# A change to a kernel

A Trainium2 kernel in Tile. Each change is traced through the code before it is run; then its result is given, and at the end why.

## The inputs

From the reference program:

~~~python
D_MODEL = 1024
BATCH = 1
SEQ = 512
DEPTH = 1
POOL_WINDOWS = (2, 4, 8, 16)
POOL_GROUPS = len(POOL_WINDOWS)
POOL_WIDTH = D_MODEL // 2
POOL_GW = POOL_WIDTH // POOL_GROUPS
N_HEADS = 16
HEAD_DIM = 64
N_KV_GROUPS = 2
HPG = N_HEADS // N_KV_GROUPS
NSA_WIDTH = N_HEADS * HEAD_DIM
KV_WIDTH = N_KV_GROUPS * HEAD_DIM
CMP_LEN = 32
CMP_STRIDE = 16
CMP_HIDDEN = 256
SEL_BLOCK = 64
N_SEL = 16
WINDOW = 512
Q_BLOCK = 64
SEL_BONUS = 1e4
NEG_INF = -1e30
ROPE_THETA = 10000.0
D_FF = 4 * D_MODEL
RMS_EPS = 1e-6
IN_SIZES = (POOL_WIDTH, NSA_WIDTH, KV_WIDTH, KV_WIDTH, KV_WIDTH, KV_WIDTH, KV_WIDTH, KV_WIDTH, 3 * N_HEADS, 2 * D_MODEL)
N_IN = sum(IN_SIZES)
IN_SPLITS = tuple(int(v) for v in np.cumsum(IN_SIZES)[:-1])
kernel_name = 'hybrid_pool_nsa_gated_trunk'
_drawn_inputs = setup_inputs
def setup_inputs(seed: int = 0) -> dict:
    key = jax.random.key(seed)
    ks = jax.random.split(key, 20)
    f32 = jnp.float32
    def nrm(k, shape, fan_in):
        return jax.random.normal(k, shape, f32) * (fan_in ** -0.5)
    return {
        'x': jax.random.normal(ks[0], (BATCH, SEQ, D_MODEL), f32),
        'norm_mix': 1.0 + 0.05 * jax.random.normal(ks[1], (DEPTH, D_MODEL), f32),
        'w_in': nrm(ks[2], (DEPTH, D_MODEL, N_IN), D_MODEL),
        'w_pool': nrm(ks[3], (DEPTH, POOL_GROUPS, POOL_GW, POOL_GW), POOL_GW),
        'pool_scale': 1.0 + 0.1 * jax.random.normal(ks[4], (DEPTH, POOL_WIDTH), f32),
        'pe_k': 0.1 * jax.random.normal(ks[5], (DEPTH, CMP_LEN, HEAD_DIM), f32),
        'pe_v': 0.1 * jax.random.normal(ks[6], (DEPTH, CMP_LEN, HEAD_DIM), f32),
        'w_ck1': nrm(ks[7], (DEPTH, CMP_LEN * HEAD_DIM, CMP_HIDDEN), CMP_LEN * HEAD_DIM),
        'w_ck2': nrm(ks[8], (DEPTH, CMP_HIDDEN, HEAD_DIM), CMP_HIDDEN),
        'w_cv1': nrm(ks[9], (DEPTH, CMP_LEN * HEAD_DIM, CMP_HIDDEN), CMP_LEN * HEAD_DIM),
        'w_cv2': nrm(ks[10], (DEPTH, CMP_HIDDEN, HEAD_DIM), CMP_HIDDEN),
        'w_proj_pool': nrm(ks[11], (DEPTH, POOL_WIDTH, D_MODEL), POOL_WIDTH),
        'w_proj_nsa': nrm(ks[12], (DEPTH, NSA_WIDTH, D_MODEL), NSA_WIDTH),
        'w_out': nrm(ks[13], (DEPTH, D_MODEL, D_MODEL), D_MODEL),
        'norm_mlp': 1.0 + 0.05 * jax.random.normal(ks[14], (DEPTH, D_MODEL), f32),
        'w_ff1': nrm(ks[15], (DEPTH, D_MODEL, D_FF), D_MODEL),
        'w_ff2': nrm(ks[16], (DEPTH, D_FF, D_MODEL), D_FF),
        'norm_final': 1.0 + 0.05 * jax.random.normal(ks[17], (D_MODEL,), f32),
    }
def setup_inputs(seed=0):
    import zlib
    import numpy as np
    out = dict(_drawn_inputs(seed))
    spreads = {}
    factors = {'pe_k': 8.0, 'pe_v': 3.605}
    for name, (base, spread) in spreads.items():
        noise = np.random.default_rng([zlib.crc32(name.encode()), seed]).standard_normal(out[name].shape)
        drawn = base * np.exp(spread * noise) if base else spread * noise
        out[name] = __import__('jax').numpy.asarray(drawn.astype(out[name].dtype))
    for name, factor in factors.items():
        out[name] = (out[name] * factor).astype(out[name].dtype)
    return out
~~~

## The kernel

This version passes the check below. Parts that the changes do not touch are left out, as marked.

~~~python
from collections import deque
from contextlib import ExitStack, nullcontext
import numpy as np
import concourse.bacc as bacc
import concourse.bass as bass
import concourse.tile as tile
from concourse import mybir
from concourse._compat import with_exitstack
from concourse.bass_utils import run_bass_kernel_spmd
from concourse.masks import make_identity
F32 = mybir.dt.float32
FR = mybir.dt.float32r
# ... lines 13 to 16 left out
S = 512
# ... lines 18 to 21 left out
NT = S // 128
S_BANKS, T_BANKS, F_BANKS = 3, 2, 2
LAG, PLAG = 4, 2
P_BUFS, PT_BUFS = 5, 3
# ... lines 26 to 51 left out
def trunk(ctx: ExitStack, tc: tile.TileContext, A, out):
    nc = tc.nc
    PE, ACT, DVE, POOL = nc.tensor, nc.scalar, nc.vector, nc.gpsimd
    PSUM = bass.MemoryType.PSUM
    def pool(name, **kw):
        return tc.tile_pool(name=name, bufs=1, reuse_waits="tile", **kw)
    x_d = A["x"].rearrange("b s d -> (b s) d")
# ... lines 59 to 61 left out
    w_pp, w_pn, w_o = A["w_proj_pool"][0], A["w_proj_nsa"][0], A["w_out"][0]
# ... lines 63 to 69 left out
    MA = cp.tile([128, 8, S], F32, name="MA")
    GB = cp.tile([128, 8, S], F32, name="GB")
    GBf = GB.rearrange("p j t -> p (j t)")
    WL, LD = [], []
    RAW = 4
# ... lines 75 to 81 left out
    def add_rows(key, w, r0, c0):
        add_w(key, [(w[r0:r0 + 256, c0:c0 + 512].rearrange("(k p) c -> p k c", p=128), 0)])
    def add_key(k):
# ... lines 85 to 87 left out
        elif k[:2] in ("wk", "wv"):
            w = A["w_c" + k[1] + "1"][0]
            add_w(k, [(w[512 * i:512 * i + 512, :].rearrange("(k p) c -> p k c", p=128), 0)])
        elif k[0] == "V":
            k0, k1 = ((0, 3), (3, 6), (6, 8))[i]
            wv = w_in[k0 * 128:k1 * 128, :].rearrange("(k p) c -> p k c", p=128)
            add_w(k, [(wv[:, :, 1920:2048], 0), (wv[:, :, 2176:2352], 128)])
        elif k == "wpool":
            add_w(k, [(w_pool.rearrange("g c d -> c g d"), 0)])
        elif k[:2] == "pp":
            add_w(k, [(w_pp[:, 256 * i:256 * i + 256].rearrange("(k p) c -> p k c", p=128), 0)])
        else:
            c0 = {"u": 0, "q": 512, "ga": 2352, "gb": 3376}[k[:-1]]
            add_cols(k, w_in, c0 + 128 * i)
    IN_COLS = {"ck": 1536, "cv": 1664, "ks": 1792, "kw": 2048}
    P1 = ("ck ks u0 wk0 wk1 u1 wk2 u2 kw wk3 cv V0 V1 V2 wv0 u3 wv1 q0 wv2 wpool ga0 ga1 wv3 ga2 q1 "
          "ga3 ga4 ga5 q2 ga6 ga7 pp0 pp1 pp2 pp3").split()
    FILL2 = "gb0 q3 q4 q5 gb1 gb2 q6 gb3 q7 gb4 gb5 gb6 gb7".split()
    for k in P1 + FILL2:
# ... lines 107 to 123 stand in the diff
            "(k p) c -> p k c", p=128) for i in range(2) for j in range(2)}
    def add_group(layer, c, g):
        q = quarters(layer, c, g)
        of = {"A" + k: v for k, v in q.items()}
        final = layer == 2 and c == LAST
        for o in ("S1", "S3", "S2", "S4")[:4 if final else 4 - layer]:
            of[o] = dp.tile([128, 4, 256], F32, name=f"{o}_{layer}{c}{g}")
        jobs.append((of["S1"], q["21"], q["22"]))
        jobs.append((of["S3"], q["11"], q["21"]))
        if late:
            jobs.append(late.pop())
        if layer == 1:
            late.append((of["S2"], of["S1"], q["11"]))
        if final:
            jobs.append((of["S2"], of["S3"], q["22"]))
            jobs.append((of["S4"], of["S2"], q["12"]))
        return of
    SUM_OF, PLUS = {}, {}
    SUMS = {"S2": "S4", "A12": "S4"}, {"S3": "S2", "A22": "S2", "S2": "S4"}
    def add_turn(layer, c, of, turn):
        for g, o in turn:
            key = f"{o}{layer}{c}{g}"
            to = SUMS[layer - 1].get(o) if "S4" not in of[g] else None
# ... lines 147 to 156 left out
    for c in range(4):
        of = [add_group(1, c, g) for g in range(2)]
# ... lines 159 to 164 left out
        if c < LAST:
            of = [add_group(2, c, g) for g in range(2)]
            seen = {}
            turn = []
            for o in OUT_TURN:
                g = seen.get(o, 0)
                seen[o] = g + 1
                turn.append((g, o))
            add_turn(2, c, of, turn)
        else:
            of = [add_group(2, c, 0)]
            add_turn(2, c, of, [(0, o) for o in LAST_TURN[0]])
            for i in range(4):
                add_rows(f"f2{c}1{i}", w_f2, 1024 * c + 256 * i, 512)
            add_turn(2, c, of, [(0, o) for o in LAST_TURN[1]])
    dest = {}
    raws, hls = {}, {}
# ... lines 182 to 187 stand in the diff
            return False
        segs = LD[i]
        a = segs[0][0].shape[1]
        b = sum(s.shape[2] for s, _ in segs)
        assert a * b <= 1024
        if not by_name() or st["kept"] < RAW:
            st["kept"] += by_name()
            t = wp.tile([128, 1024], F32, tag="raw", bufs=RAW, name=f"raw{i}")
        elif spare:
            t = spare.pop(0)
        else:
            return False
# ... lines 200 to 216 stand in the diff
        spare.extend(tiles)
        while spare and by_name() and emit_load():
            pass
    def make_sum(load):
        if st["sums"] < len(jobs):
            to, q, _ = jobs[st["sums"]]
            while any(q is jobs[n][0] for n in begun):
                add_sum()
            with tc.issue_after(load.ins):
                nc.sync.dma_start(to, q)
            begun.append(st["sums"])
            st["sums"] += 1
    def add_sum(behind=None):
        to, _, q = jobs[begun.popleft()]
        with tc.issue_after(behind.ins) if behind else nullcontext():
            POOL.dma_start(to, q, accum_op=ALU.add)
# ... lines 233 to 239 stand in the diff
            else:
                slots_hl.append(slots_hl.pop(0))
            return slots_hl[-1]
        return [wp.tile([128, 1024], FR, tag=f"w{e}", bufs=2, name=f"w{e}{i}") for e in "hl"]
    def group_steps(i):
        key, at = WL[i]
        if i in PLUS:
            while st["load"] <= PLUS[i]:
                assert emit_load()
            t = raws.pop(PLUS[i])[0]
            DVE.tensor_tensor(t, t, held[key], op=ALU.add)
            give_back(held.pop(key))
            yield
        elif isinstance(at, str):
            t = held.pop(key)
        else:
            while st["load"] <= at:
                assert emit_load()
            t = raws.pop(at)[0]
        h, l = slot_of(i)
        ACT.activation(h, t, AF.Copy)
        yield
        DVE.tensor_tensor(l, t, h.bitcast(F32), op=ALU.subtract)
        hls[i] = tuple(x.rearrange("p (a b) -> p a b", a=4) for x in (h, l))
        to = SUM_OF.get(key)
        if to is None:
            give_back(t)
        elif to not in held:
            held[to] = t
        else:
            yield
# ... lines 271 to 283 stand in the diff
            return
        at = WL[i][1]
        if "h" not in part:
            while st["load"] <= at:
                assert emit_load()
            if WL[i][0] in dest:
                h, l = dest[WL[i][0]][:2]
            else:
                h, l = slot_of(i)
            part.update(h=h, l=l, half=0)
        h, l = part["h"], part["l"]
        t, a, b = raws[at]
        n = a * b
        cut = (a // 2) * b
        sl = slice(0, cut) if part["half"] == 0 else slice(cut, n)
        if sl.stop > sl.start:
            if mode["first"] is POOL:
                POOL.tensor_scalar(h[:, sl], t[:, sl], 1.0, 1.0, op0=ALU.mult, op1=ALU.mult)
            else:
                ACT.activation(h[:, sl], t[:, sl], AF.Copy)
            eng = POOL if mode["first"] or part["half"] and mode["pool"] else DVE
            eng.tensor_tensor(l[:, sl], t[:, sl], h[:, sl].bitcast(F32), op=ALU.subtract)
        if part["half"] == 0:
            part["half"] = 1
            return
        part.clear()
        st["prep"] += 1
        raws.pop(at)
        if st["load"] > RAW + MLP0:
            give_back(t)
        else:
            emit_load()
            if st["kept"] == RAW:
                give_back()
        hls[i] = (h[:, :n].rearrange("p (a b) -> p a b", a=a), l[:, :n].rearrange("p (a b) -> p a b", a=a))
    def ahead():
# ... lines 320 to 326 stand in the diff
        place = dest.get(WL[i][0], (None, None, "ring"))[2]
        if any(dest.get(WL[j][0], (None, None, "ring"))[2] == place for j in range(st["use"], i)):
            return
        emit_prep_half()
    def use(key):
        i = st["use"]
        st["use"] += 1
        assert WL[i][0] == key, (WL[i][0], key)
        while st["prep"] <= i:
            emit_prep_half()
        return hls.pop(i)
    def mms(ps, prods, first=True, last=True):
        n = len(prods)
        for j, (a, b) in enumerate(prods):
            PE.matmul(ps, a, b, start=first and j == 0, stop=last and j == n - 1, skip_group_check=True)
    def split_products(aH, aL, bH, bL):
        return [(aH, bH), (aH, bL), (aL, bH)]
    def pieces(ps, prods, k=4):
# ... lines 345 to 351 left out
    side = deque()
    def step_side():
        for _ in range(len(side)):
            g = side.popleft()
            try:
                next(g)
                side.append(g)
            except StopIteration:
                pass
# ... lines 361 to 364 left out
        for _ in gen:
# ... lines 366 to 369 left out
    def fm_products(wH, wL, xT, sub=0, nk=8, tok=slice(0, S)):
        prods = []
# ... lines 372 to 375 left out
    def fm_halves(keys, psp, posts, tag, xT):
        ws, ps = [], []
        for h in range(2):
            tok = slice(256 * h, 256 * h + 256)
            for i, k in enumerate(keys):
                if h == 0:
                    ws.append(use(k))
                    ps.append(psp.tile([128, S], F32, tag=tag[0], bufs=tag[1], name="psF"))
                prods = fm_products(ws[i][0], ws[i][1], xT, tok=tok)
                if h == 0:
                    prods = prods[0::3] + prods[2::3] + prods[1::3]
# ... lines 387 to 397 left out
    def fm(key, psp, post, xT=hT, sub=0, nk=8):
        wH, wL = use(key) if isinstance(key, str) else key
        ps = psp.tile([128, S], F32, tag="F", bufs=f_banks[0], name="psF")
# ... lines 401 to 406 left out
        return bass.AP(tensor=v.tensor, offset=v.offset, ap=[[0, 128], [1, n]])
# ... lines 408 to 451 left out
    psg = [ps1.tile([128, 512], F32, tag="M", bufs=2, name="psM") for _ in range(2)]
# ... lines 453 to 456 left out
        for _ in range(n):
            PE.transpose(psw[:, 0:128], ident, ident)
    def behind(made):
        return tc.issue_after(made.ins)
# ... lines 461 to 479 left out
    def evac0(i, after=None):
# ... lines 481 to 495 left out
    r, _ = evac0(1)
# ... lines 497 to 506 left out
    first = fm_halves(("ck", "ks"), ps1, (lambda ps: first_posts[0](ps), lambda ps: first_posts[1](ps)), ("F", 2), hT)
# ... lines 508 to 514 left out
    made = []
# ... lines 516 to 532 left out
    def rope(ps, scale, done, after=0):
# ... lines 534 to 537 left out
        ACT.activation(xr, ps, AF.Copy, scale=scale)
# ... lines 539 to 548 left out
        def add(c):
            with behind(slot["low"]) if in_slots else nullcontext():
                DVE.tensor_tensor(xr[:, c], xr[:, c], sw[:, c], op=ALU.add)
# ... lines 552 to 565 left out
        for _ in done(xr):
            yield
        scored["rope"] = 0
    def k_done(br):
        def done(k):
# ... lines 571 to 581 left out
    def q_done(p):
        def done(q):
# ... lines 584 to 605 left out
            def post(ps):
                kc = GBf[:, 0:1024].rearrange("p (g t) -> p g t", g=2)
                for g in range(2):
                    ACT.activation(kc[0:64, g, :], ps[64 * g:64 * g + 64, :], AF.Copy)
                    ACT.activation(kc[64:128, g, 0:S - 1], ps[64 * g:64 * g + 64, 1:S], AF.Copy)
                a = GBf[:, 1024:2048].rearrange("p (j n) -> p j n", j=16)
                POOL.memset(a[:, :, 31:64:32], 0.0)
                o = 0 if kv == "k" else 16
                for g in range(2):
                    v = bass.AP(tensor=kc.tensor, offset=kc[:, g, :].offset,
                                ap=[list(kc.ap[0]), [2, 16], [16, 31]])
                    DVE.tensor_tensor(a[:, :, 32 * g:32 * g + 31], v,
                                      pec[:, o:o + 16, None].to_broadcast([128, 16, 31]), op=ALU.add)
                t = p1.tile([128, 16, 128], FR, tag="cA", bufs=1, name="cA")
                DVE.tensor_copy(t[:, :, 0:64], a)
                DVE.tensor_tensor(t[:, :, 64:128], a, t[:, :, 0:64].bitcast(F32), op=ALU.subtract)
                cA[kv] = t
# ... lines 623 to 661 left out
            pt = ps1.tile([128, 2, 64], F32, tag="M", bufs=2, name="psM")
# ... lines 663 to 668 left out
            pm = ps1.tile([128, 2, 64], F32, tag="M", bufs=2, name="psM")
# ... lines 670 to 705 left out
            def post(ps):
                w = 2 << g
                assert not mixing
                mixing.append(g)
                u = oTf[:, 528 * (g % 2):528 * (g % 2) + 528]
                DVE.memset(u[:, 0:16], 0.0)
                ACT.activation(u[:, 16:], ps, AF.Copy)
                yield
                cur = u
                sh = 1
                while sh < w:
                    nx = GBf[:, 2560 + 528 * (sh % 3 - 1):2560 + 528 * (sh % 3)]
                    DVE.tensor_tensor(nx[:, sh:], cur[:, sh:], cur[:, 0:16 + S - sh], op=ALU.add)
                    cur = nx
                    sh *= 2
                    yield
                d = GBf[:, 2048:2560]
                DVE.scalar_tensor_tensor(d, cur[:, 16:], 1.0 / w, u[:, 16:], op0=ALU.mult, op1=ALU.subtract)
                yield
                DVE.tensor_tensor(d[:, 0:w], cur[:, 16:16 + w], cst[:, C_RC:C_RC + w], op=ALU.mult)
                DVE.tensor_tensor(d[:, 0:w], d[:, 0:w], u[:, 16:16 + w], op=ALU.subtract)
                ACT.activation(yd[0][:, g, :], d, AF.Copy)
                DVE.tensor_tensor(yd[1][:, g, :], d, yd[0][:, g, :].bitcast(F32), op=ALU.subtract)
                mixing.clear()
# ... lines 730 to 759 left out
        pr = ps1.tile([128, 36], F32, tag="M", bufs=2, name="psM")
        PE.transpose(pr, rows, ident[0:36, 0:36])
        DVE.tensor_copy(pec, pr)
        for _ in first:
# ... lines 764 to 781 left out
                def post(ps, j=i):
                    ACT.activation(MA[:, j, :], ps, AF.Sigmoid)
# ... lines 784 to 789 left out
                    def post(ps, jj=2 * i + e):
                        DVE.tensor_tensor(MA[:, jj, :], ps, MA[:, jj, :], op=ALU.mult)
# ... lines 792 to 798 left out
    with ExitStack() as c2:
        p2 = c2.enter_context(pool("p2"))
        ps2 = c2.enter_context(pool("ps2", space=PSUM))
        def fill2():
            for k in FILL2:
# ... lines 804 to 808 left out
                else:
                    def post(ps, i=i):
                        ACT.activation(GB[:, i, :], ps, AF.Copy)
# ... lines 812 to 823 left out
        free, ready, split = [], [], set()
        def split_ready():
            while free and ready:
                p, half = ready.pop(0)
# ... lines 828 to 831 left out
        def proj_k(w, k):
            mms(w[2], split_products(w[0][:, k, :], w[1][:, k, :], OT[0][:, k, :], OT[1][:, k, :]),
                first=k == 0, last=k == 7)
# ... lines 835 to 845 left out
        def cmp_scores(p):
            g = p // 4
            ps = ps2.tile([128, NT, 2, 64], F32, tag="S", bufs=S_BANKS, name="psC")
            for qb in range(NT):
                for h in range(2):
                    PE.matmul(ps[:, qb, h, :], Q[p][:, h, 128 * qb:128 * qb + 128], KC[g], start=True, stop=True,
                              skip_group_check=True)
# ... lines 853 to 898 left out
        PT = {}
        O = {}
        def score_pe(i):
            p, half, br, qb, h = slots[i]
# ... lines 903 to 913 left out
        def blocks(i):
            p, half, br, qb, h = slots[i]
# ... lines 916 to 919 left out
        def smax(i):
            p, half, br, qb, h = slots[i]
# ... lines 922 to 935 left out
        def expo(i):
            p, half, br, qb, h = slots[i]
# ... lines 938 to 942 left out
        def weight(i):
            p, half, br, qb, h = slots[i]
# ... lines 945 to 955 left out
        def pt_tile(i):
            p, half, br, qb, h = slots[i]
            key = (p, br, qb)
            if key not in PT:
                PT[key] = [p2.tile([128, 4, 2, 128], FR, tag=f"PT{e}", bufs=PT_BUFS, name="PT") for e in range(2)]
            return PT[key]
        def turn_pe(i):
            p, half, br, qb, h = slots[i]
# ... lines 964 to 981 left out
        def pv(i):
            p, half, br, qb, h = slots[i]
            g = p // 4
            if (p, half) not in O:
                O[p, half] = [ps2.tile([128, 2, 2, 128], F32, tag="O", bufs=1, name="psO"), 2 if half == 0 else 4]
# ... lines 987 to 992 left out
            last = O[p, half][1] == 0
# ... lines 994 to 1010 left out
        while 0 not in PTc:
# ... lines 1012 to 1016 left out
        after = deque()
        score_pe(0)
        for i in range(n + LAG + PLAG):
# ... lines 1020 to 1037 left out
            if 0 <= i - 1 < n:
                last = weight(i - 1)
# ... lines 1040 to 1053 left out
        for _ in filler:
# ... lines 1055 to 1065 left out
        for k in range(5, 8):
            ahead()
            proj_k(early[1], k)
        merge(1, early[1][2])
        wH, wL = use("pn2")
        ps = ps2.tile([128, S], F32, tag="T", bufs=T_BANKS, name="psT")
        for _ in pieces(ps, fm_products(wH, wL, OT)):
            pass
        merge(2, ps)
    at.close()
    e2.close()
    p3 = ctx.enter_context(pool("p3"))
    ps3 = ctx.enter_context(pool("ps3", space=PSUM))
# ... lines 1079 to 1086 stand in the diff
        wH, wL = use(key)
        ps = bank()
# ... lines 1089 to 1109 stand in the diff
            for k in range(8):
                wH, wL = ws[k // 2]
                prods += split_products(*aT(k, t), wH[:, k % 2, :], wL[:, k % 2, :])
            for _ in pieces(ps, prods):
                step_side()
            post(t, ps)
    def keep(keys, tiles):
        for i, k in enumerate(keys):
            dest[k] = [t.rearrange("p k c -> p (k c)")[:, 1024 * i:1024 * i + 1024] for t in tiles] + [k]
    p4 = ctx.enter_context(pool("p4"))
    MAf = MA.rearrange("p j t -> p (j t)")
    def quarter(f, i):
        return f[:, 1024 * i:1024 * i + 1024].rearrange("p (k t) -> p k t", k=4)
    XQ = {b: quarter(MAf, i) for i, b in enumerate(("11", "12", "21", "22"))}
    XT = quarter(GBf, 0)
    turned = [0]
    Rf = [R.rearrange("p j t -> p (j t)") for R in (R1, R2)]
    XB = {b: [quarter(f, i) for f in Rf] for i, b in enumerate(("11", "21", "22", "T1"))}
    slots_hl.insert(0, [p4.tile([128, 1024], FR, name=f"w3{e}") for e in "hl"])
    give_back(p4.tile([128, 1024], F32, name="raw5"))
    def add_x(t, h, ps):
        DVE.tensor_tensor(X1[t][:, 512 * h:512 * h + 512], ps, X1[t][:, 512 * h:512 * h + 512], op=ALU.add)
    def square_sum(t, h):
        junk = p4.tile([128, 512], F32, tag="junk", bufs=1, name="junk")
        ACT.activation(junk, X1[t][:, 512 * h:512 * h + 512], AF.Square, accum_out=sq[:, t, h:h + 1])
        if h == 0:
            DVE.tensor_scalar(sq[:, t, 2:3], sq[:, t, 0:1], 1.0 / D, EPS, op0=ALU.mult, op1=ALU.add)
    def normed(t, out_t):
        ACT.activation(sq[:, t, 3:4], sq[:, t, 1:2], AF.Sqrt, bias=sq[:, t, 2:3], scale=1.0 / D)
        DVE.reciprocal(sq[:, t, 4:5], sq[:, t, 3:4])
# ... lines 1140 to 1145 stand in the diff
        nc.sync.dma_start(gB, bcast(A["norm_mlp"][0], D))
        mT = (q3.tile([128, 8, S], FR, name="mH"), q3.tile([128, 8, S], FR, name="mL"))
        W1 = (q3.tile([128, 8, S], FR, name="W1H"), q3.tile([128, 8, S], FR, name="W1L"))
        keep([f"wo1{i}" for i in range(4)], W1)
        def mTs(k, t):
            return [m[:, k, 128 * t:128 * t + 128] for m in mT]
        ACT.activation(tick, GB[:, 7, 0:1], AF.Sqrt)
        def split_m(j):
            ACT.activation(mT[0][:, j, :], GB[:, j, :], AF.Copy)
# ... lines 1155 to 1169 stand in the diff
            square_sum(t, 1)
            normed(t, xs)
            for _ in range(5):
                yield
            th, sl = t // 2, slice(128 * (t % 2), 128 * (t % 2) + 128)
            for a in range(2):
                pt = bank()
                for k in range(4):
                    PE.transpose(pt[:, 128 * k:128 * k + 128], xs[:, 512 * a + 128 * k:512 * a + 128 * k + 128], ident)
                src = pt[:, :].rearrange("p (k c) -> p k c", k=4)
                b = f"{a + 1}{th + 1}"
                if b != "12":
                    ACT.activation(XB[b][0][:, :, sl], src, AF.Copy)
                ACT.activation(XQ[b][:, :, sl], src, AF.Copy)
                if b != "12":
                    DVE.tensor_tensor(XB[b][1][:, :, sl], src, XB[b][0][:, :, sl].bitcast(F32), op=ALU.subtract)
                yield
            if th == 0:
                return
            for o, d, x, y in (("T1", XT, XQ["11"], XQ["12"]), ("T3", XQ["12"], XQ["22"], XQ["12"]),
                               ("T2", XQ["11"], XQ["22"], XT), ("T4", XQ["21"], XQ["11"], XQ["21"])):
                DVE.tensor_tensor(d[:, :, sl], x[:, :, sl], y[:, :, sl], op=ALU.add if o == "T2" else ALU.subtract)
                ACT.activation(XB[o][0][:, :, sl], d[:, :, sl], AF.Copy)
                yield
                DVE.tensor_tensor(XB[o][1][:, :, sl], d[:, :, sl], XB[o][0][:, :, sl].bitcast(F32), op=ALU.subtract)
# ... lines 1195 to 1228 stand in the diff
            self.s = pair(GBf, 6 + g)
            self.u2, self.u3, self.c21 = pair(MAf, 6 + g), pair(MAf, 0), pair(MAf, 1)
            self.ps, self.done = {}, set()
        def pe(self, o):
            key = f"{o}1{self.c}{self.g}"
            until(lambda: o not in self.NEEDS or self.NEEDS[o] in self.done)
            if not self.done:
                side.append(self.main())
            name, x, *at = self.X[o]
            def mm(out, w, f, k, u, v, **kw):
                PE.matmul(out, w[u][:, k, 128 * f:128 * f + 128], XB[x][v][:, k, :], **kw)
            if not at:
                self.ps[name] = bank()
            product(self.ps[name], key, not at, mm)
            if at:
                side.append(self.last(name, *at))
            self.done.add(o)
        NEEDS = {"A12": "s", "A22": "u3", "S4": "u2"}
        X = {"A11": ("a", "11"), "S2": ("b", "T2"), "S3": ("c", "T3"), "S1": ("d", "T1"),
# ... lines 1248 to 1263 left out
        def last(self, name, f, th):
# ... lines 1265 to 1268 left out
            to = {"c": self.c21, "d": self.u2}[name]
# ... lines 1270 to 1273 left out
    class Hidden:
        def __init__(self, last):
            self.last = last
            self.here = set()
            for f in range(2):
                side.append(self.sums(f))
        def of(self, b):
            return XB["T2"] if b == "12" else YB[b]
        def split(self, b, f, src):
            hi, lo = (halves(x, f) for x in self.of(b))
            ACT.activation(hi, src, AF.Copy)
            yield
            yield
            DVE.tensor_tensor(lo, src, hi.bitcast(F32), op=ALU.subtract)
            self.here.add((b, f))
# ... lines 1289 to 1297 left out
        def ready(self, b):
            return (b, 0) in self.here and (b, 1) in self.here
        def sums(self, f):
            f11, f12, f21, f22 = (halves(YF[b], f) for b in ("11", "12", "21", "22"))
            while not {("11", f), ("12", f)} <= self.here:
                yield
            DVE.tensor_tensor(f11, f11, f12, op=ALU.subtract)
            yield
            yield from self.split("T1", f, f11)
            while ("22", f) not in self.here:
                yield
            if self.last:
                yield from self.split("12", f, f12)
            DVE.tensor_tensor(f12, f22, f12, op=ALU.subtract)
            yield
            DVE.tensor_tensor(f22, f22, f11, op=ALU.add)
            yield
            side.append(self.split("T3", f, f12))
            while ("21", f) not in self.here:
                yield
            DVE.tensor_tensor(f21, f22, f21, op=ALU.subtract)
            yield
            yield from self.split("T2", f, f22)
            yield from self.split("T4", f, f21)
# ... lines 1322 to 1366 stand in the diff
            n = seen.get(o, 0)
            seen[o] = n + 1
            groups[n].pe(o)
    mode["pool"] = False
    for c in range(4):
        Y = Hidden(c == LAST)
        gs = [Group(c, g, Y) for g in range(2)]
        if c == 0:
            for o in FIRST[0]:
                for g in gs:
                    g.pe(o)
            while not turned[0]:
                step_side()
# ... lines 1380 to 1398 left out
    def last_half(w, t, cols=slice(0, 512), rows=range(4)):
        prods = []
# ... lines 1401 to 1416 left out
    ps = [bank() for _ in range(2)]
# ... lines 1418 to 1462 left out
def kernel(**inputs):
# ... lines 1464 to 1466 left out
    A = {n: nc.dram_tensor(n, v.shape, mybir.dt.from_np(v.dtype), kind="ExternalInput").ap()
# ... lines 1468 to 1474 left out
~~~

## The check

Each version is built for the chip and then run in the instruction-level simulator with its race detector on. The run must end, and the outputs must be finite and agree with the reference within bounds. A version can fail by a data race, a semaphore race, a deadlock, NaN or inf, wrong values, a read of memory that it has not written, or a refusal by the build. The simulator fills memory that was never written with NaN and refuses most reads of bytes that still belong to an earlier tile. Tile gives a tile its slot at its first write; tiles of one tag take their slots in the order in which the code first writes them, while other ready work may be reordered; a deadlock over slots is found when the kernel is built. The race detector takes semaphore waits and drains, with what follows from them, as order. Queue order serves between TensorE's matmuls and transposes, except in the row-tile case below; on another engine it does not order a compute instruction's write after an earlier compute instruction's read, whatever the distance. It also counts as data races, when nothing orders them, two engines on one PSUM bank and 32-partition quadrant, reads included; two matmuls from different row tiles of one tiling mode into one bank and quadrant; and two Pool instructions in which different Q7 cores both read or both write the same 16 partitions, the cores being counted from each operand's start partition. A wait on an engine's compute instruction covers its earlier compute instructions. Most reads of SBUF or PSUM bytes last written under another tensor's name are refused, padding included.

## Change 1, to the kernel above

~~~diff
--- before.py
+++ after.py
@@ -107,17 +107,31 @@
         add_key(k)
     for j in range(8):
         add_cols(f"pn{j}", w_pn, 128 * j)
-    for h in range(2):
-        for i in range(4):
-            add_rows(f"wo{h}{i}", w_o, 256 * i, 512 * h)
+        if j in (5, 6):
+            add_rows(f"wo1{j - 5}", w_o, 256 * (j - 5), 512)
+    WO_LATE = {"A22": 2, "S4": 3}
+    WO_TURN = ("A11", "S1", "S3", "S2", "A12", "A22", "S4")
+    wo_at = {}
+    dp = ctx.enter_context(tc.tile_pool(name="sums", bufs=1, space=bass.MemoryType.DRAM))
+    jobs, late = [], []
+    wo_of = {f"A{i + 1}{j + 1}": w_o[512 * j:512 * j + 512, 256 * i:256 * i + 256].rearrange("(k p) c -> p k c", p=128)
+             for i in range(2) for j in range(2)}
+    for o, x, y in (("S1", "A21", "A22"), ("S3", "A11", "A21"), ("S2", "S1", "A11")):
+        wo_of[o] = dp.tile([128, 4, 256], F32, name=f"{o}_o")
+        jobs.append((wo_of[o], wo_of[x], wo_of[y]))
+    for o in WO_TURN:
+        if o in wo_of:
+            wo_at[o] = len(LD)
+            LD.append([(wo_of[o], 0)])
+        WL.append((f"{o}2o0", None))
+        if o in WO_LATE:
+            add_rows(f"wo1{WO_LATE[o]}", w_o, 256 * WO_LATE[o], 512)
     MLP0 = len(LD)
     LAST = 3
     FIRST = ("A11", "A12"), ("S1", "S3", "S2"), ("A22", "S4")
     IN_TURN = ("A11", "S3", "S1", "S2", "A12", "A22", "S4")
     OUT_TURN = ("A11", "A11", "S1", "S1", "A12", "S3", "A12", "S3", "A22", "A22", "S2", "S4", "S2", "S4")
     LAST_TURN = ("A11", "S1", "A12"), ("S3", "A22", "S2", "S4")
-    dp = ctx.enter_context(tc.tile_pool(name="sums", bufs=1, space=bass.MemoryType.DRAM))
-    jobs, late = [], []
     def quarters(layer, c, g):
         w, r, o = ((w_f1, 0, 1024 * c + 512 * g), (w_f2, 1024 * c, 512 * g))[layer - 1]
         return {f"{i + 1}{j + 1}": w[r + 512 * j:r + 512 * j + 512, o + 256 * i:o + 256 * i + 256].rearrange(
@@ -182,6 +196,7 @@
     st = {"load": 0, "prep": 0, "use": 0, "kept": 0, "pairs": 0, "sums": 0}
     spare, slots_hl = [], []
     held, begun = {}, deque()
+    began = [None]
     def emit_load():
         i = st["load"]
         if i >= len(LD):
@@ -200,17 +215,17 @@
         st["load"] += 1
         v = t[:, :a * b].rearrange("p (a b) -> p a b", a=a)
         for s, o in segs:
-            began = nc.sync.dma_start(v[:, :, o:o + s.shape[2]], s)
+            began[0] = nc.sync.dma_start(v[:, :, o:o + s.shape[2]], s)
         raws[i] = (t, a, b)
         if sums_after(i):
-            make_sum(began)
+            make_sum(began[0])
         if i >= len(P1) + len(FILL2) + 4 and (len(begun) > 2 or begun and st["sums"] == len(jobs)):
             add_sum()
         return True
     def sums_after(i):
         if i < MLP0:
-            return len(P1) + 3 <= i < len(P1) + len(FILL2) + 8
-        return i % 3 == 0
+            return len(P1) + 3 <= i < len(P1) + len(FILL2) or i >= MLP0 - 2
+        return i < MLP0 + 6 or i % 3 == 0
     def by_name():
         return st["load"] >= MLP0
     def give_back(*tiles):
@@ -233,7 +248,7 @@
     part = {}
     mode = {"pool": False, "first": POOL}
     def slot_of(i):
-        if st["kept"]:
+        if st["kept"] or WL[i][1] is None:
             if st["pairs"] < 2:
                 st["pairs"] += 1
                 slots_hl.append([wp.tile([128, 1024], FR, tag=f"w{e}", bufs=2, name=f"w{e}{i}") for e in "hl"])
@@ -271,13 +286,40 @@
             DVE.tensor_tensor(t, t, held[to], op=ALU.add)
             give_back(held[to])
             held[to] = t
+    kept = {}
+    def wo_steps(i):
+        o = WL[i][0][:-3]
+        if o in wo_at:
+            while st["load"] <= wo_at[o]:
+                assert emit_load()
+            kept[o] = raws.pop(wo_at[o])[0]
+        h, l = slot_of(i)
+        t = kept.pop("A12" if o == "S4" else o)
+        ACT.activation(h, t, AF.Copy)
+        yield
+        DVE.tensor_tensor(l, t, h.bitcast(F32), op=ALU.subtract)
+        hls[i] = tuple(x.rearrange("p (a b) -> p a b", a=4) for x in (h, l))
+        if o == "A12":
+            yield
+            DVE.tensor_tensor(t, t, kept["S2"], op=ALU.add)
+        if o in ("A12", "S2"):
+            kept[o] = t
+            if o == "S2":
+                return
+            kept.pop("S2")
+        if st["load"] > RAW + MLP0:
+            give_back(t)
+        else:
+            emit_load()
+            if st["kept"] == RAW:
+                give_back()
     def emit_prep_half():
         i = st["prep"]
         if i >= len(WL):
             return
         if WL[i][0][0] in "AS":
             if "gen" not in part:
-                part["gen"] = group_steps(i)
+                part["gen"] = (wo_steps if WL[i][1] is None else group_steps)(i)
             if next(part["gen"], True):
                 part.clear()
                 st["prep"] += 1
@@ -320,7 +362,7 @@
         i = st["prep"]
         if i >= len(WL) or i > st["use"] + 3:
             return
-        if st["kept"] and WL[i][0] not in dest:
+        if (st["kept"] or WL[i][1] is None) and WL[i][0] not in dest:
             if sum(WL[j][0] not in dest for j in range(st["use"] - 1, i)) < max(2, len(slots_hl)):
                 emit_prep_half()
             return
@@ -1079,8 +1121,6 @@
     XX = p3.tile([128, NT, D], F32, name="x1")
     X1 = [XX[:, t, :] for t in range(NT)]
     sq = p3.tile([128, NT, 8], F32, name="sq")
-    for t in range(NT):
-        nc.sync.dma_start(X1[t], x_d[128 * t:128 * t + 128, :])
     def bank():
         return ps3.tile([128, S], F32, tag="B", bufs=8, name="psB")
     def fm3(key, post, xT):
@@ -1089,21 +1129,7 @@
         for _ in pieces(ps, fm_products(wH, wL, xT)):
             step_side()
         post(ps)
-    def tm3(key, half, aT, post):
-        ps = [bank() for _ in range(NT)]
-        for i in range(4):
-            wH, wL = use(f"{key}{half}{i}")
-            for t in range(NT):
-                prods = []
-                for k in range(2):
-                    prods += split_products(*aT(2 * i + k, t), wH[:, k, :], wL[:, k, :])
-                mms(ps[t], prods, first=i == 0, last=i == 3)
-                ahead()
-                if i == 3:
-                    post(t, ps[t])
-                step_side()
-    def tm3_resident(key, half, aT, post):
-        ws = [use(f"{key}{half}{i}") for i in range(4)]
+    def tm3_resident(ws, aT, post):
         for t in range(NT):
             ps = bank()
             prods = []
@@ -1140,6 +1166,63 @@
         for h in range(2):
             c = slice(512 * h, 512 * h + 512)
             DVE.scalar_tensor_tensor(out_t[:, c], X1[t][:, c], sq[:, t, 4:5], gB[:, c], op0=ALU.mult, op1=ALU.mult)
+    def pair(f, i):
+        return f[:, 512 * i:512 * i + 512]
+    def product(ps, key, first, mm):
+        w, n = use(key), 0
+        for f in range(2):
+            for k in range(4):
+                for u, v in ((0, 0), (0, 1), (1, 0)):
+                    mm(ps[:, 256 * f:256 * f + 256], w, f, k, u, v, start=first and n == 0, stop=n == 23,
+                       skip_group_check=True)
+                    n += 1
+                    if n % 6 == 0:
+                        ahead()
+                        step_side()
+    def until(ready):
+        while not ready():
+            assert side
+            step_side()
+    class Out:
+        def __init__(self, c, h, Y):
+            self.c, self.h, self.Y = c, h, Y
+            self.U = pair(MAf, 4 + h)
+            self.first = c in (0, "o")
+            self.ps, self.done = {}, set()
+        X = {"A11": ("a", "11"), "S1": ("d", "T1"), "A12": ("a", "21"), "S2": ("b", "T2"), "S4": ("d", "22"),
+             "S3": ("c", "T3"), "A22": ("c", "T4")}
+        AFTER = {"A12": "A11", "S4": "S1", "A22": "S3"}
+        def pe(self, o):
+            name, y = self.X[o]
+            until(lambda: self.Y.ready(y) and (o not in self.AFTER or self.AFTER[o] in self.done))
+            def mm(out, w, f, k, u, v, **kw):
+                PE.matmul(out, self.Y.of(y)[u][:, k, 128 * f:128 * f + 128], w[v][:, k, :], **kw)
+            if o not in self.AFTER:
+                self.ps[name] = bank()
+            product(self.ps[name], f"{o}2{self.c}{self.h}", o not in self.AFTER, mm)
+            side.append(self.take(o, self.ps[name]))
+        def quarter(self, i, j):
+            c = 512 * self.h + 256 * i
+            return XX[:, 2 * j:2 * j + 2, c:c + 256]
+        def take(self, o, ps):
+            yield
+            if o in ("A11", "S2"):
+                if o == "A11" and self.first:
+                    ACT.activation(self.U, ps, AF.Copy)
+                else:
+                    DVE.tensor_tensor(self.U, self.U, ps, op=ALU.add if o == "A11" else ALU.subtract)
+            else:
+                i, j = {"A12": (0, 0), "S4": (0, 1), "A22": (1, 0)}.get(o, (1, 1))
+                x = self.quarter(i, j)
+                DVE.tensor_tensor(x, x, ps.rearrange("p (t c) -> p t c", t=2), op=ALU.subtract if i else ALU.add)
+            self.done.add(o)
+        def fold(self):
+            for i, j in ((0, 1), (1, 0), (1, 1)):
+                x = self.quarter(i, j)
+                DVE.tensor_tensor(x, x, self.U.rearrange("p (t c) -> p t c", t=2), op=ALU.subtract if i else ALU.add)
+                yield
+                yield
+                yield
     with ExitStack() as c3:
         q3 = c3.enter_context(pool("q3"))
         gB = q3.tile([128, D], F32, name="gB1")
@@ -1155,15 +1238,64 @@
             DVE.tensor_tensor(mT[1][:, j, :], GB[:, j, :], mT[0][:, j, :].bitcast(F32), op=ALU.subtract)
         for j in range(3):
             split_m(j)
+        w1 = []
+        class Merged:
+            made = {b: [m[:, 4 * i:4 * i + 4, 256 * j:256 * j + 256] for m in mT]
+                    for b, i, j in (("11", 0, 0), ("21", 1, 0), ("22", 1, 1))}
+            def of(self, y):
+                return self.made[y]
+            def ready(self, y):
+                return y in self.made
+            def part(self, b, js):
+                i, j = int(b[0]) - 1, int(b[1]) - 1
+                return GB[:, 4 * i + js.start:4 * i + js.stop, 256 * j:256 * j + 256]
+            def sums(self, js):
+                for to, x, y, op_ in (("12", "22", "12", ALU.subtract), ("22", "22", "11", ALU.add),
+                                      ("21", "22", "21", ALU.subtract)):
+                    DVE.tensor_tensor(self.part(to, js), self.part(x, js), self.part(y, js), op=op_)
+                    yield
+            def split(self):
+                for o, b, n in (("T1", "11", 1), ("T3", "12", 0), ("T2", "22", 2), ("T4", "21", 3)):
+                    h, l = (quarter(f, n) for f in Rf)
+                    x = self.part(b, slice(0, 4))
+                    ACT.activation(h, x, AF.Copy)
+                    yield
+                    DVE.tensor_tensor(l, x, h.bitcast(F32), op=ALU.subtract)
+                    self.made[o] = h, l
+        M = Merged()
         for j in range(3, 8):
             def post(ps, j=j):
                 merge(j, ps)
                 split_m(j)
             fm3(f"pn{j}", post, OT)
-        def post0(t, ps):
-            add_x(t, 0, ps)
-            square_sum(t, 0)
-        tm3("wo", 0, mTs, post0)
+            if j in (5, 6):
+                w1.append(use(f"wo1{j - 5}"))
+            if j >= 6:
+                with behind(began[0]):
+                    for t in (2 * j - 12, 2 * j - 11):
+                        nc.sync.dma_start(X1[t], x_d[128 * t:128 * t + 128, :])
+            if j == 3:
+                x, y = (M.part(b, slice(0, 4)) for b in ("11", "12"))
+                DVE.tensor_tensor(x, x, y, op=ALU.subtract)
+            elif j % 2:
+                side.append(M.sums(slice(j - 5, j - 3)))
+        side.append(M.split())
+        first = Out("o", 0, M)
+        for o in WO_TURN:
+            first.pe(o)
+            if o in WO_LATE:
+                w1.append(use(f"wo1{WO_LATE[o]}"))
+        def folded0():
+            while first.done != set(first.X):
+                yield
+            for n, _ in enumerate(first.fold()):
+                if n % 3 == 0:
+                    yield
+            for t in range(NT):
+                square_sum(t, 0)
+            summed.append(0)
+        summed = []
+        side.append(folded0())
         def to_fm(t):
             xs = q3.tile([128, D], F32, tag="xs", bufs=1, name="xs")
             add_x(t, 1, PS1[t])
@@ -1195,34 +1327,18 @@
             turned[0] += t == 3
         PS1 = {}
         def post1(t, ps):
+            until(lambda: summed)
             PS1[t] = ps
             g = to_fm(t)
             next(g)
             side.append(g)
-        tm3_resident("wo", 1, mTs, post1)
+        tm3_resident(w1, mTs, post1)
     a4 = ctx.enter_context(pool("a4"))
     for b in ("T2", "T3", "T4"):
         XB[b] = [a4.tile([128, 4, 256], FR, name=f"x{b}{e}") for e in "HL"]
-    def pair(f, i):
-        return f[:, 512 * i:512 * i + 512]
     YB = {b: [a4.tile([128, 4, 256], FR, name=f"y{b}{e}") for e in "HL"]
           for b in ("11", "21", "22", "T1", "T2", "T3", "T4")}
     YF = {"11": quarter(GBf, 0), "12": quarter(GBf, 1), "21": quarter(GBf, 2), "22": quarter(MAf, 1)}
-    def product(ps, key, first, mm):
-        w, n = use(key), 0
-        for f in range(2):
-            for k in range(4):
-                for u, v in ((0, 0), (0, 1), (1, 0)):
-                    mm(ps[:, 256 * f:256 * f + 256], w, f, k, u, v, start=first and n == 0, stop=n == 23,
-                       skip_group_check=True)
-                    n += 1
-                    if n % 6 == 0:
-                        ahead()
-                        step_side()
-    def until(ready):
-        while not ready():
-            assert side
-            step_side()
     class Group:
         def __init__(self, c, g, Y):
             self.c, self.g, self.Y = c, g, Y
@@ -1322,45 +1438,6 @@
         def plain_of(self, k, t):
             x = self.of(f"{k // 4 + 1}{t // 2 + 1}")
             return [y[:, k % 4, 128 * (t % 2):128 * (t % 2) + 128] for y in x]
-    class Out:
-        def __init__(self, c, h, Y):
-            self.c, self.h, self.Y = c, h, Y
-            self.U = pair(MAf, 4 + h)
-            self.ps, self.done = {}, set()
-        X = {"A11": ("a", "11"), "S1": ("d", "T1"), "A12": ("a", "21"), "S2": ("b", "T2"), "S4": ("d", "22"),
-             "S3": ("c", "T3"), "A22": ("c", "T4")}
-        AFTER = {"A12": "A11", "S4": "S1", "A22": "S3"}
-        def pe(self, o):
-            name, y = self.X[o]
-            until(lambda: self.Y.ready(y) and (o not in self.AFTER or self.AFTER[o] in self.done))
-            def mm(out, w, f, k, u, v, **kw):
-                PE.matmul(out, YB[y][u][:, k, 128 * f:128 * f + 128], w[v][:, k, :], **kw)
-            if o not in self.AFTER:
-                self.ps[name] = bank()
-            product(self.ps[name], f"{o}2{self.c}{self.h}", o not in self.AFTER, mm)
-            side.append(self.take(o, self.ps[name]))
-        def quarter(self, i, j):
-            c = 512 * self.h + 256 * i
-            return XX[:, 2 * j:2 * j + 2, c:c + 256]
-        def take(self, o, ps):
-            yield
-            if o in ("A11", "S2"):
-                if o == "A11" and self.c == 0:
-                    ACT.activation(self.U, ps, AF.Copy)
-                else:
-                    DVE.tensor_tensor(self.U, self.U, ps, op=ALU.add if o == "A11" else ALU.subtract)
-            else:
-                i, j = {"A12": (0, 0), "S4": (0, 1), "A22": (1, 0)}.get(o, (1, 1))
-                x = self.quarter(i, j)
-                DVE.tensor_tensor(x, x, ps.rearrange("p (t c) -> p t c", t=2), op=ALU.subtract if i else ALU.add)
-            self.done.add(o)
-        def fold(self):
-            for i, j in ((0, 1), (1, 0), (1, 1)):
-                x = self.quarter(i, j)
-                DVE.tensor_tensor(x, x, self.U.rearrange("p (t c) -> p t c", t=2), op=ALU.subtract if i else ALU.add)
-                yield
-                yield
-                yield
     def in_turn(groups, turn):
         seen = {}
         for o in turn:
~~~

### Trace

1. Hunks in order.
 - Queue: `wo0*` goes. `wo10`/`wo11` follow `pn5`/`pn6`; seven keys `A112o0`...`S42o0` enter `WL` with `at` None, `wo12` after `A22`, `wo13` after `S4`. DRAM tiles `S1_o`, `S3_o`, `S2_o` and three jobs come first.
 - `began` becomes a list cell.
 - `sums_after` moves later.
 - `slot_of`, `ahead`: named weight pairs from the first `wo` product on.
 - `wo_steps`: raw tiles kept in `kept`.
 - The x loads move to `j` 6 and 7; `tm3` is removed; `tm3_resident` takes `ws`.
 - `pair`, `product`, `until`, `Out` move up. `Merged` reworks GB in place and writes quarters of R1/R2. `first`, `folded0` and a wait on `summed` are added.

2. Queue indices. P1 has 35 keys and FILL2 has 13, so `pn0..5` are loads 48 to 53, `wo10` 54, `pn6` 55, `wo11` 56, `pn7` 57, `A11` 58, `S1` 59, `S3` 60, `S2` 61, `A12` 62, `A22` 63, `wo12` 64, `wo13` 65; MLP0 = 66. The uses run pn5, wo10, pn6, wo11, pn7, A11, S1, S3, S2, A12, A22, wo12, S4, wo13, which is `WL` order. `"A112o0"[:-3]` is `A11` and `"S12o0"[:-3]` is `S1`; the assertion in `use` holds.

3. Could a load read a DRAM sum before both of its DMAs are emitted? Jobs 0 to 9 start at loads 38 to 47. Job 2 has `q` = `S1_o`, the same object as `jobs[0][0]`, so its `while any(...)` adds job 0 at load 40. Job 7 (S2 of group 0) needs job 3, so load 45 pops whichever of 1, 2 and 3 are still in `begun`. All three `wo` sums are complete by load 45, before load 59. Jobs 4 to 7 are added at loads 52 to 55 at the latest. Jobs 8, 9 and 10 are added by loads 64, 65 and 66 at the latest. Job 10 is group 1's S2 of c=0, read no earlier than load 74 in the `FIRST` order. This closes for the start.

4. Does the later schedule fall behind? One chunk has 24 loads (six per group in each layer: layer 1 builds S4 from held tiles, layer 2 builds S2 from held tiles and S4 from one extra load), but ten jobs against eight starts. Write m for the MLP job number and r for load minus 66. Six starts lie at r = 0..5, so m = 15 starts at r = 6 and later ones at 3m − 39; each is added by about 3m − 33.
 - For c=2, S2 of group 1 is m = 27, added at 48; its chunk begins at 48 and reads S2 a few loads on.
 - For c=3, S1/S3 of group 0 (m = 30, 31) are added at 57 and 60, before 72. S2 of group 0 (m = 34) is added at 69, before 75.
 - S2 of group 1 (m = 37): start 72. At 75 job 38 pops 36; at 78 job 39 has `q` = job 38's tile, so 37 and 38 are popped and 39 follows. If group 1 follows group 0, the read is r = 81; if the two alternate operand by operand, it is 79. Either is past 78. The lines that build this turn are left out.
 - The last layer's sums are read from r = 84 on. Closed, with little margin in one place.

5. Raw tiles. Is there ever a fifth live tile under `bufs=4`? Each prep emits one load. `S2` returns without one and stays in `kept`; `A12` frees S2 and emits one; `S4` consumes no load, frees A12 and emits one. The live count stays four. After `A22`, load 66 is the first by-name tile, with A12, wo12 and wo13 live: four. wo12, S4 and wo13 bring loads 67, 68, 69, so `st["kept"]` reaches 4 exactly at the last one, and `give_back()` loads 70 into `raw5`. The count is then 71 > 70, so only by-name tiles are returned. Balanced.

6. Weight pairs. `slots_hl` already holds `w3`. A11 appends pair A, S1 pair B (the ring slots of pn6 and pn7, awaited by Tile). S3 pops `w3`, S2 takes A, A12 takes B. Could a pair be overwritten ahead of its matmuls in program order? With `len(slots_hl)` 3, `ahead` permits fewer than three non-dest keys from `use-1`; A is refilled only once S1 or later is in use. While pn7 is in use with A11 prepared, the sum is 2 and the limit 2, so S1 waits. `wo12`/`wo13` are in `dest`, each with its own place. Closed by the `< max(2, len(slots_hl))` line.

7. Algebra. Jobs give S1 = A21+A22, S3 = A11+A21, S2 = S1+A11. `wo_steps` adds `kept["S2"]` into A12 only after its high and low parts are emitted, and S4 reads `kept.pop("A12")`: S4 = S2+A12. Block `A{i+1}{j+1}` takes rows 512j and columns 256i, as `quarters` does. On the token side: 11−12; 22−12; 22+(11−12); that minus 21. These are T1, T3, T2, T4 in the order of `Hidden.sums`. Values agree up to rounding.

8. Does `split` read GB before `sums` finishes? The j=3 subtraction comes after `split_m(3)`; `sums(0:2)` is queued at j=5 with rows 4 and 5 merged and split, and steps during pn6. `sums(2:4)` is queued at j=7 ahead of `split`. Round one: "12" summed, T1 high. Round two: "22" summed, T1 low, T3 high. Round three: "21" summed, T3 low, T2 high. Round four: T4 high. Every read follows its write in program order, under the name GB. `made["11"]`, `"21"`, `"22"` point into `mT`, filled by `split_m` for all eight rows before `first.pe`.

9. R1/R2 quarters are written after the last `fm3`, and `to_fm` rewrites them only after all `first.pe` calls are emitted. Which earlier values sit there is left out, but the writes follow every printed read of `OT`. All four quarters are written before `PE.matmul` reads them, because `ready(y)` demands `made`.

10. PSUM. `product` starts only at n = 0; the PSUM page of the Trainium skill says this clears the bank's bits for the written quadrants, so the f=1 half overwrites first and then accumulates. A12 adds on bank "a" with `first` False, after `until` sees A11 in `done`, meaning its ACT read is emitted; Tile serializes the same bank. Four banks for the names plus one for `fm3` or `post1` fit in eight.

11. U is MA row 4. `merge(4)` is emitted before `ACT.activation(self.U, ps, AF.Copy)`, `self.first` being true for "o", so U is initialised. XQ["21"] covers it later, but `post1` waits on `summed`, set after `fold`. c=0 initialises U again.

12. x loads: j=6 gives t 0, 1 and j=7 gives 2, 3, before any `take` touches XX. `behind(began[0])` names a sync-queue DMA already emitted, so no backward edge arises. `square_sum(t, 0)` comes after `fold`, and `normed` after `until(lambda: summed)`; `until` always has `folded0` in `side`. Scoping: `quarter(f, n)` inside `Merged.split` resolves to the trunk function, and `mT` is a closure name.

13. Weighing. No fault was found. The riskiest access is the load of the c=3, group 1 S2 sum, at r = 79 at the earliest, closed by `while any(q is jobs[n][0] for n in begun): add_sum()` at r = 78. Remaining doubt lies in the omitted turn lines and in rounding. The forecast is a pass.

Verdict before the run: it passes the check (chance of passing: 80 in 100).

### Result

The version passed the check. It also gave the right result on a Trainium2 chip.

## Why change 1 passed

A near version read memory that it had not written, or went out of bounds:

~~~text
RuntimeError: Attempt to read data for sbuf tensor sq_4676 (id: 555) accessed memory that's potentially conflicting with
  - cst_119 (line 454, id: 14)
~~~

From that version to this one (the hunks that bear on the fault; 12 others are left out):

~~~diff
--- before.py
+++ after.py
@@ -1280,11 +1284,16 @@
         for o in WO_TURN:
             first.pe(o)
+            if o in WO_LATE:
+                w1.append(use(f"wo1{WO_LATE[o]}"))
         def folded0():
             while first.done != set(first.X):
                 yield
-            yield from first.fold()
+            for n, _ in enumerate(first.fold()):
+                if n % 3 == 0:
+                    yield
             for t in range(NT):
                 square_sum(t, 0)
-                yield
+            summed.append(0)
+        summed = []
         side.append(folded0())
         def to_fm(t):
@@ -1319,4 +1328,5 @@
         PS1 = {}
         def post1(t, ps):
+            until(lambda: summed)
             PS1[t] = ps
             g = to_fm(t)
~~~

The easiest break is column 2 of `sq`. `normed` takes `bias=sq[:, t, 2:3]`, which up to then only `square_sum(t, 0)` writes. That call sits in the side generator `folded0`, while `to_fm(t)` reaches `normed` on its first `next(g)`.

In this version `post1` opens with `until(lambda: summed)`. `summed.append(0)` follows the fold and all four `square_sum(t, 0)` calls, so the writes of column 2 are emitted first.

The near version lacked both. Its `folded0` ran `yield from first.fold()`, which yields nine times, then yielded after each `square_sum`, and `post1` went straight to `to_fm`. The read could therefore be emitted before its producer. The message fits: a read of `sq` meets bytes last held by `cst`. It prints no column; `sq[:, t, 2:3]` is likely, since columns 0, 1, 3 and 4 are each written directly before their printed readers.

The deciding rule is the check's own: most reads of bytes last written under another tensor's name are refused. Tile orders conflicting accesses as the program emits them, so no semaphore can repair a producer emitted after its reader. The same wait also keeps `XQ["21"]` (MA rows 4 and 5) from being written over `U` (MA row 4) before `fold` has read it.

The trace in hindsight. Step 12 decided it: "`normed` after `until(lambda: summed)`", with step 11 giving the same guard for `U`. Step 13 ranked another access as riskiest, the DRAM sum at r = 79 against its add at r = 78; the near run failed on `sq` instead.



Step 4 rests on turn lines that are left out. Step 9 rests on unseen contents of R1/R2. The pass settles the simulator side of both doubts and of rounding; the right result on the chip was reported separately.

To carry over. When a statistic's write moves into a side generator that advances by yields, check that every reader emitted from another path first waits on a flag set after the last write, and count the yields if it does not.
